# A change to a kernel

A Trainium2 kernel in raw Bass. Each change is traced through the code before it is run; then its result is given, and at the end why.

## The inputs

From the reference program:

~~~python
D_MODEL = 1024
BATCH = 1
SEQ = 256
DEPTH = 1
POOL_WIDTH = D_MODEL // 2
POOL_WINDOWS = (2, 4, 8, 16)
POOL_GROUPS = len(POOL_WINDOWS)
POOL_GC = POOL_WIDTH // POOL_GROUPS
HEAD_DIM = 64
ATTN_HEADS = (D_MODEL // 2) // HEAD_DIM
ATTN_WIDTH = ATTN_HEADS * HEAD_DIM
MOBA_BLOCK = 256
MOBA_TOPK = 3
QUERY_CHUNK = 64
ROPE_THETA = 500000.0
ROT_DIM = HEAD_DIM // 4
N_BRANCH = 2
IN_WIDTH = 2 * POOL_WIDTH + 4 * ATTN_WIDTH + N_BRANCH * D_MODEL
EPS = 1e-6
DEPTH_2 = 2
CHUNK = 64
Q_BLOCK = 128
N_HEADS_SB = 8
N_HEADS_DIFF = 4
N_HEADS_CHUNK = D_MODEL // HEAD_DIM
D_SB = N_HEADS_SB * HEAD_DIM
D_DIFF = N_HEADS_DIFF * 2 * HEAD_DIM
D_MIX = D_SB + D_DIFF
D_IN_EVEN = 3 * D_SB + 3 * D_DIFF
ROT_DIM_2 = HEAD_DIM // 4
LEFT_CHUNKS = 8
BAND = (LEFT_CHUNKS + 1) * CHUNK
REL_CLIP = 128
N_REL = 2 * REL_CLIP + 1
D_FF_DENSE = 2816
N_EXPERTS = 8
TOP_K = 2
D_FF_EXPERT = 3584
RMS_EPS = 1e-6
N_EVEN = (DEPTH_2 + 1) // 2
N_ODD = DEPTH_2 // 2
F32 = jnp.float32
DEPTH_3 = 2
def setup_inputs(seed=0):
    out = dict(first_inputs(seed))
    for name, value in second_inputs(seed + 1).items():
        if name != "x":
            out[name + "_2"] = value
    for name, value in third_inputs(seed + 2).items():
        if name != "x":
            out[name + "_3"] = value
    return out
def setup_inputs(seed=0):
    import zlib
    import numpy as np
    out = dict(_drawn_inputs(seed))
    spreads = {}
    factors = {'b_ada': 2.69,
     'ev_q_norm_2': 3.016,
     'od_attn_norm_2': 2.671,
     'od_q_norm_2': 3.609,
     'od_k_norm_2': 3.009,
     'nsa_pe_k_3': 64.0,
     'nsa_pe_v_3': 4.875,
     'norm_g_3': 3.029,
     'nsa_w_ck1_3': 4.294,
     'nsa_w_ck2_3': 4.076}
    for name, (base, spread) in spreads.items():
        noise = np.random.default_rng([zlib.crc32(name.encode()), seed]).standard_normal(out[name].shape)
        drawn = base * np.exp(spread * noise) if base else spread * noise
        out[name] = jnp.asarray(drawn.astype(out[name].dtype))
    for name, factor in factors.items():
        out[name] = (out[name] * factor).astype(out[name].dtype)
    return out
~~~

## The kernel

This version passes the check below. Parts that the changes do not touch are left out, as marked.

~~~python
from contextlib import ExitStack
import numpy as np
import concourse.bass as bass
from concourse import mybir
F32 = mybir.dt.float32
F32R = mybir.dt.float32r
BF16 = mybir.dt.bfloat16
I32 = mybir.dt.int32
ALU = mybir.AluOpType
ACT = mybir.ActivationFunctionType
AX = mybir.AxisListType
S = 256
TT = S // 128
D = 1024
KD = D // 128
# ... lines 16 to 23 left out
NEXP = 8
# ... lines 25 to 29 left out
CPAD = 32
# ... lines 31 to 56 left out
def shape_constants():
# ... lines 58 to 63 left out
    end = (np.arange(128) % CPAD) * 16 + 31
# ... lines 65 to 83 left out
def build(nc, t):
    ctx = ExitStack()
    with ctx:
# ... lines 87 to 90 left out
        X = sb("X", [128, TT, D])
        XTH = sb("XTH", [128, KD, S], F32R)
        XTL = sb("XTL", [128, KD, S], F32R)
        HTH = sb("HTH", [128, 4, S], F32R)
        HTL = sb("HTL", [128, 4, S], F32R)
        P = sb("P", [128, TT, 5120])
        QT = sb("QT", [128, 8, S])
        KT = sb("KT", [128, 8, S])
        O = sb("O", [128, TT, D])
# ... lines 100 to 116 left out
        stat = sb("stat", [128, 64])
# ... lines 118 to 122 left out
        bank = [ctx.enter_context(nc.psum_tensor(f"bank{b}", [128, 512], F32)) for b in range(8)]
        E = [scr[:, 384 * i:384 * i + 384] for i in range(3)]
        E_KEYS, E_COLS = KT[:, 4:6, :].rearrange("p a s -> p (a s)")[:, 0:384], P[:, 0, 512:896]
        PT = [scr[:, 1152:1536], scr[:, 1536:1920]]
        RW = scr[:, 0:KD * NEXP].rearrange("p (k e) -> p k e", e=NEXP)
# ... lines 128 to 141 left out
        def kcols(w, c0, n, k0=0, nk=KD):
# ... lines 143 to 153 left out
        in1_order = [1024, 1536, 2048, 0, 512, 2560, 3072, 3584, 4096, 4608]
# ... lines 155 to 188 left out
        NF = len(ff)
        c_gate, c_up, c_down = [None] * NF, [None] * NF, [None] * NF
        for f, (c0, n) in enumerate(ff):
# ... lines 192 to 195 left out
        c_in3 = [cols(w["od_w_qkv_2"], 512 * i, 512) for i in range(6)]
# ... lines 197 to 239 left out
        consumed = sem("consumed")
# ... lines 241 to 244 left out
        def beyond(n, count):
            end = n + 1
# ... lines 247 to 258 left out
        const_set = sem("const_set")
# ... lines 260 to 264 left out
        proj_act = sem("proj_act")
        tall_set, tall_turned = sem("tall_set"), sem("tall_turned")
        scored, maxed, exped, turned, copied, valued, grouped = (
            sem(x) for x in ("scored", "maxed", "exped", "turned", "copied", "valued", "grouped"))
        base = {"turn": 0, "turn_act": 0, "turn_dve": 0, "proj_act": 0, "unit": 0, "group": 0}
        class Transposes:
            def __init__(self, items, split=False, banks=(4, 5, 6, 7)):
                self.banks = banks
                self.items, self.n, self.split = items, -(-len(items) // 2), split
                self.b, self.ba, self.bd = base["turn"], base["turn_act"], base["turn_dve"]
                self.na = self.n if split else (self.n + 1) // 2
                self.nd = self.n if split else self.n // 2
                base["turn"] += self.n
                base["turn_act"] += self.na
                base["turn_dve"] += self.nd
            def pe(self, pe, ready=lambda i: None, first=0, end=None):
                for i in range(first, self.n if end is None else end):
                    ready(i)
                    if i >= 4 and self.split:
                        pe.wait_ge(turn_dve, self.bd + i - 3)
                    elif i >= 4:
                        pe.wait_ge(turn_dve if i % 2 else turn_act, (self.bd if i % 2 else self.ba) + (i - 4) // 2 + 1)
                    for j, (src, _, _) in enumerate(self.items[2 * i:2 * i + 2]):
                        for tt in range(TT):
                            last = nc.tensor.transpose(self.at(i)[:, j * S + tt * 128:j * S + tt * 128 + 128],
                                                       src(tt), ident[:, :])
                    last.then_inc(turn_ready, 1)
            def act(self, act, first=0, end=None):
                for i in range(first, self.n if end is None else end, 1 if self.split else 2):
                    act.wait_ge(turn_ready, self.b + i + 1)
                    for j, (_, dest, scale) in enumerate(self.items[2 * i:2 * i + 2]):
                        last = nc.scalar.activation(dest[0] if self.split else dest, self.at(i)[:, j * S:j * S + S],
                                                    ACT.Copy, scale=1.0 if scale is None else scale)
                    last.then_inc(turn_act, 1)
            def dve(self, dve, first=0, end=None):
                for i in range(first if self.split else 1, self.n if end is None else end, 1 if self.split else 2):
                    if self.split:
                        dve.wait_ge(turn_act, self.ba + i + 1)
# ... lines 303 to 316 left out
            def wait(self, eng):
                eng.wait_ge(turn_act, self.ba + self.na)
                if self.nd:
                    eng.wait_ge(turn_dve, self.bd + self.nd)
            def wait_tiles(self, eng, n):
                eng.wait_ge(turn_dve, self.bd + -(-n // 2))
        class HeadTransposes:
            def __init__(self, queries, keys):
                self.groups = [(False, *q) for q in queries] + [(True, *k) for k in keys]
                self.n = len(self.groups)
                self.b, self.ba, self.bd = base["turn"], base["turn_act"], base["turn_dve"]
                self.na, self.nd = (self.n + 1) // 2, self.n // 2
                base["turn"] += self.n
                base["turn_act"] += self.na
                base["turn_dve"] += self.nd
            def pe(self, pe, first=0, end=None):
                for i in range(first, self.n if end is None else end):
                    key, srcs, _, _ = self.groups[i]
                    if i >= 4:
                        pe.wait_ge(turn_dve if i % 2 else turn_act, (self.bd if i % 2 else self.ba) + (i - 4) // 2 + 1)
                    for j, src in enumerate(srcs):
                        for tt in range(TT):
                            at_ = j * S + (1 - tt if key else tt) * 128
                            last = nc.tensor.transpose(bank[4 + i % 4][:, at_:at_ + 128], src(tt), ident[:, :])
                    last.then_inc(turn_ready, 1)
            def act(self, act, first=0, end=None):
                for i in range(first, self.n if end is None else end, 2):
                    key, _, dest, how = self.groups[i]
                    src = bank[4 + i % 4][:, :]
                    act.wait_ge(turn_ready, self.b + i + 1)
                    nc.scalar.activation(dest, src, ACT.Copy, scale=how).then_inc(turn_act, 1)
            def dve(self, dve, first=0, end=None):
                for i in range(first + 1, self.n if end is None else end, 2):
                    key, _, dest, how = self.groups[i]
                    src = bank[4 + i % 4][:, :]
                    dve.wait_ge(turn_ready, self.b + i + 1)
                    nc.vector.tensor_scalar(dest, src, how, None, ALU.mult).then_inc(turn_dve, 1)
            def wait(self, eng):
                eng.wait_ge(turn_act, self.ba + self.na)
                eng.wait_ge(turn_dve, self.bd + self.nd)
            def wait_queries(self, eng):
                eng.wait_ge(turn_act, self.ba + 2)
                eng.wait_ge(turn_dve, self.bd + 2)
        def three(out, x, wt, k, start, stop, check=False):
            nc.tensor.matmul(out, x[0], wt[0][:, k, :], start=start, stop=False, skip_group_check=check)
# ... lines 362 to 374 stand in the diff
                steps += [(c, part) for c in range(by_parts, len(self.jobs)) for part in range(len(self.jobs[c][0]))]
                for c, part in steps:
                    chunks, width, _, _ = self.jobs[c]
                    if part == 0 and c in beside:
                        beside[c]()
                    if part == 0 and c >= max(2, by_parts):
                        pe.wait_ge(proj_act, self.ba + c - 1)
# ... lines 382 to 385 left out
                    if c == self.narrow:
# ... lines 387 to 411 left out
            def turn_columns(self, pe, n):
                width = self.jobs[self.narrow][1]
                pe.wait_ge(tall_set, n)
                for tt in range(TT):
                    last = nc.tensor.transpose(self.narrow_tokens(tt), self.tall[:, tt * 128:tt * 128 + 128],
                                               ident[0:width, 0:width])
                last.then_inc(tall_turned, 1)
            def narrow_act(self, act, n):
                _, width, dest, func = self.jobs[self.narrow]
                act.wait_ge(tall_turned, n)
                for tt in range(TT):
                    last = nc.scalar.activation(dest(tt), self.narrow_tokens(tt), func,
                                                scale=stat[:, self.scale + tt:self.scale + tt + 1])
                last.then_inc(proj_act, 1)
            def act(self, act, beside={}, during={}):
                for c, (chunks, width, dest, func) in enumerate(self.jobs):
# ... lines 428 to 431 left out
                    if c == self.narrow:
                        nc.scalar.activation(self.tall, bank[2 * c % 4][0:width, 0:S], ACT.Copy).then_inc(tall_set, 1)
# ... lines 434 to 441 left out
            def dve(self, dve, beside={}, during={}):
                for c, (chunks, _, _, _) in enumerate(self.jobs):
                    split_until(dve, beyond(chunks[-1][0], SPLIT - 1))
                    if c in during:
                        during[c]()
                    if c in beside:
                        dve.wait_ge(proj_act, self.ba + c + 1)
                        beside[c]()
            def wait(self, eng):
                eng.wait_ge(proj_act, self.ba + len(self.jobs))
        class OutProduct:
            def __init__(self, chunks, lhs, outs=None, part_ps=None):
                self.chunks, self.lhs = chunks, lhs
                self.outs, self.part_ps = outs or (lambda half, tt: bank[2 * tt + half]), part_ps or out_ps
# ... lines 456 to 487 left out
            def wait(self, eng):
                used(eng, self.chunks[-1][0])
        class Attention:
            def __init__(self, units, dv, bias, finish, pe_mask=None, bias_ready=None, fourth=E_COLS, spare_ready=None):
                self.spare_ready = spare_ready
                self.units, self.dv, self.bias, self.finish = units, dv, bias, finish
                self.pe_mask, self.bias_ready = pe_mask, bias_ready
                self.E = E + [fourth]
                self.G = 512 // dv
                self.u, self.g = base["unit"], base["group"]
                base["unit"] += len(units)
                base["group"] += len(units) // self.G
            def score_bank(self, i):
                return bank[(2 if i // 2 == 1 else 4) + i % 2]
            def scores(self, pe, p):
# ... lines 503 to 518 left out
            def turn(self, pe, j):
                pe.wait_ge(exped, self.u + j + 1)
                if j >= 2:
                    pe.wait_ge(copied, self.u + j - 1)
                for c in range(3):
                    last = nc.tensor.transpose(bank[6 + j % 2][:, c * 128:c * 128 + 128],
                                               self.E[j % 4][:, c * 128:c * 128 + 128], ident[:, :])
                last.then_inc(turned, 1)
            def weigh(self, pe, j):
                g, uu = j // self.G, j % self.G
                pe.wait_ge(copied, self.u + j + 1)
                if uu == 0 and g >= 2:
                    pe.wait_ge(grouped, self.g + g - 1)
                v, p, o = self.units[j][2], PT[j % 2], slice(uu * self.dv, (uu + 1) * self.dv)
                nc.tensor.matmul(bank[g % 2 * 2][:, o], p[:, 0:128], v(0), start=True, stop=True,
                                 skip_group_check=True)
                nc.tensor.matmul(bank[g % 2 * 2 + 1][:, o], p[:, 128:256], v(1), start=True, stop=False,
# ... lines 536 to 557 stand in the diff
                        act.wait_ge(grouped, self.g + g - 1)
                    for t0, (a, n) in enumerate(((0, 128), (128, 256))):
                        e = self.E[i % 4][:, a:a + n]
                        last = nc.scalar.activation(e, e, ACT.Exp, bias=nmax[:, i % 4, t0:t0 + 1], scale=-1.0,
                                                    accum_out=rs[:, g % 2, t0, uu:uu + 1])
                    last.then_inc(exped, 1)
            def highest(self, dve, i):
                if self.bias_ready:
                    self.bias_ready(dve, i)
                dve.wait_ge(scored, self.u + i + 1)
                if i >= 4:
                    dve.wait_ge(turned, self.u + i - 3)
                for t0, (a, n) in enumerate(((0, 128), (128, 256))):
                    last = nc.vector.tensor_tensor_reduce(out=self.E[i % 4][:, a:a + n], in0=self.score_bank(i)[:, a:a + n],
                                                          in1=self.bias(i, t0), scale=1.0, scalar=3.0e38,
                                                          op0=ALU.add, op1=ALU.min,
                                                          accum_out=nmax[:, i % 4, t0:t0 + 1])
                last.then_inc(maxed, 1)
            def copy(self, dve, j):
                dve.wait_ge(turned, self.u + j + 1)
# ... lines 578 to 584 stand in the diff
                    p = (g + 1) * G // 2 + 2
                    due[p] = (g, (0,) if p < N - 2 else (0, 1))
                    if p < N - 2:
# ... lines 588 to 594 stand in the diff
                    for a in range(2):
                        if 1 <= p <= N:
                            self.copy(dve, 2 * (p - 1) + a)
                    if early and p == N:
                        early()
# ... lines 600 to 605 left out
            def wait(self, eng):
                eng.wait_ge(grouped, self.g + len(self.units) // self.G)
# ... lines 608 to 619 left out
        def head(h, first=0, key=None):
            rows = slice(64 * (h % 2), 64 * (h % 2) + 64)
            return QT[rows, first + h // 2, :], KT[rows, first + (h // 2 if key is None else key), :]
        def xt_dest(k):
            return XTH[:, k, :], XTL[:, k, :]
        def normed(gain, of=None):
            src = O if of is None else of
            return [(lambda tt, k=k: src[:, tt, k * 128:k * 128 + 128], xt_dest(k), gain and col(gain[0], gain[1] + k))
                    for k in range(KD)]
        xt = lambda kt, tt: (XTH[:, kt, tt * 128:tt * 128 + 128], XTL[:, kt, tt * 128:tt * 128 + 128])
        pcol = lambda c0, n: (lambda tt: P[:, tt, c0:c0 + n])
        ss_ready, ms_ready = sem("ss_ready"), sem("ms_ready")
        to_exp, exp_made, roped = sem("to_exp"), sem("exp_made"), sem("roped")
# ... lines 633 to 635 left out
        band_in, rel_in = sem("band_in"), sem("rel_in")
        ada_cols, ada_set, xn_set = sem("ada_cols"), sem("ada_set"), sem("xn_set")
# ... lines 638 to 644 stand in the diff
        BAND = O_FLAT[:, 0:1536].rearrange("p (g n) -> p g n", g=4)
        GRP = O_FLAT[:, 1536:2048].rearrange("p (g n) -> p g n", g=4)
        C = vec[:, VEC_ROWS["c"][0]:VEC_ROWS["c"][0] + 8]
        ADA_SUM = {(kind, h): P[:, i, 512 * h:512 * h + 512] for i, kind in enumerate(("scale", "shift")) for h in range(2)}
# ... lines 649 to 658 left out
        TY1 = Transposes([(lambda tt, g=g: P[:, tt, g * 128:g * 128 + 128], xt_dest(g), col("pool_scale", g))
                                 for g in range(4)], split=True, banks=(4, 5))
        up_used, up_ps = sem("up_used"), sem("up_ps")
        UP1 = OutProduct(c_pup, xt, lambda half, tt: bank[(2 * tt + half + 2) % 4], up_ps)
# ... lines 663 to 675 left out
        def halves_out(chunks, scale=None):
# ... lines 677 to 680 left out
        def plain_finish(get):
            def finish(dve, g, tiles_):
# ... lines 683 to 685 left out
                if 1 in tiles_:
                    last.then_inc(grouped, 1)
# ... lines 688 to 701 left out
        A1 = Attention([(*head(h), values(2048 + 64 * h, 64)) for h in range(8)], 64, masked,
# ... lines 703 to 712 left out
        def diff_finish(dve, g, tiles_):
# ... lines 714 to 721 left out
            last.then_inc(grouped, 1)
            dve.wait_ge(grouped, A2.g + g + 1)
# ... lines 724 to 732 left out
        A2 = Attention([(*head(u, first=4), values(2560 + 128 * (u // 2), 128)) for u in range(8)], 128,
# ... lines 734 to 743 left out
        def gate_bank(f, tt):
            return bank[4 + 2 * tt] if f else bank[tt]
# ... lines 746 to 752 stand in the diff
        def rel_ready(dve, i):
            if i == 0:
                dve.wait_ge(rel_set, 4)
        A4 = Attention([(*head(h), values(2048 + 64 * h, 64)) for h in range(16)], 64, rel_bias,
                       plain_finish(lambda: A4), bias_ready=rel_ready)
        TO4, OUT4 = halves_out(c_out3)
# ... lines 759 to 761 left out
        rw_in, r_hi, r_lo, lg_sum, lg_out = (sem("router_" + x) for x in ("in", "hi", "lo", "sum", "out"))
        RH, RL = (x[:, 0, 0:KD * NEXP].rearrange("p (k e) -> p k e", e=NEXP) for x in (HTH, HTL))
# ... lines 764 to 812 left out
        T6 = Transposes(normed(("norm3", 0), X), split=True)
        FX = O[:, :, 768:784]
        FA = O[:, :, 784:800]
        FC = O[0:16, 0, 512:768]
        P6 = Project([(c_in4[0], 512, pcol(0, 512), ACT.Copy), (c_f, 16, lambda tt: FX[:, tt, :], ACT.Copy)]
                     + [(c_in4[i], 512, pcol(512 * i, 512), ACT.Copy) for i in range(1, 6)]
                     + [(c_z4[i], 512, pcol(3072 + 512 * i, 512), ACT.Silu) for i in range(2)], xt, scale=0,
                     narrow=1, tall=O[0:16, 1, 0:256])
        TQ6 = HeadTransposes(query_pairs(0, 8, 0, -0.125), key_pairs(1024, 8, 0))
# ... lines 822 to 834 left out
        def gate6(dve):
            dve.wait_ge(grouped, A6.g + 1)
            gate_half(dve, g6, 0)
        A6 = Attention([(*head(h), values(2048 + 64 * h, 64)) for h in range(16)], 64, c_bias,
                       plain_finish(lambda: A6), pe_mask=mask_past, bias_ready=c_ready)
        g6 = sem("g6")
        TO6, OUT6 = halves_out(c_out4)
        T7 = Transposes(normed(("norm3", 8), X), split=True)
        P7 = Project([(c_in5[i], 512, pcol(in5_order[i], 512), ACT.Copy) for i in range(5)]
                     + [(c_g5, 48, pcol(2560, 48), ACT.Sigmoid)]
                     + [(c_z5[i], 512, pcol(3072 + 512 * i, 512), ACT.Silu) for i in range(2)], xt, scale=0,
                     narrow=5, tall=scr[0:48, 1664:1920])
# ... lines 847 to 963 left out
        def roots(act, view):
            counts["act_root"] = counts.get("act_root", 0) + 1
            act.wait_ge(ss_ready, counts["act_root"])
            nc.scalar.activation(view, view, ACT.Sqrt).then_inc(ms_ready, 1)
# ... lines 968 to 982 left out
        def square(act, tt, src, col0=0, to=1):
# ... lines 984 to 991 left out
        def late_tiles(pe, seam, T):
            pe.wait_ge(x_half, 4 * seam + 3)
            return lambda: T.pe(pe, halves_ready(pe, seam), 2)
# ... lines 995 to 1001 left out
        def add_to_x(dve, seam, last_part, T, before=lambda: None, beside=lambda: None, outs=lambda half, tt: bank[2 * tt + half]):
# ... lines 1003 to 1035 left out
        def head_sums(dve, c0):
            for tt in range(TT):
                last = nc.vector.tensor_tensor(O[:, tt, :], P[:, tt, c0:c0 + D], P[:, tt, c0:c0 + D], ALU.mult)
            link(dve, last)
            for tt in range(TT):
                last = nc.vector.tensor_reduce(stat[:, 16 + 16 * tt:32 + 16 * tt],
                                               O[:, tt, :].rearrange("p (h d) -> p h d", d=DH), AX.X, ALU.add)
            link(dve, last)
            counts["root"] = counts.get("root", 0) + 1
            nc.vector.tensor_scalar(stat[:, 16:48], stat[:, 16:48], 1.0 / DH, EPS, ALU.mult, ALU.add).then_inc(ss_ready, 1)
        def head_norm(dve, c0, gains):
            dve.wait_ge(ms_ready, counts["root"])
            link(dve, nc.vector.reciprocal(stat[:, 16:48], stat[:, 16:48]))
            for tt in range(TT):
                v = P[:, tt, c0:c0 + D].rearrange("p (h d) -> p h d", d=DH)
                last = nc.vector.tensor_tensor(v, v, stat[:, 16 + 16 * tt:32 + 16 * tt].unsqueeze(2).to_broadcast([128, 16, DH]),
                                               ALU.mult)
            link(dve, last)
            for tt in range(TT):
                for h, n, name in gains:
                    v = P[:, tt, c0 + h * DH:c0 + (h + n) * DH].rearrange("p (h d) -> p h d", d=DH)
                    last = nc.vector.tensor_tensor(v, v, row(name).unsqueeze(1).to_broadcast([128, n, DH]), ALU.mult)
            link(dve, last)
# ... lines 1059 to 1126 left out
        def _(sp):
# ... lines 1128 to 1149 left out
            gate, up, down = (t[n][0] for n in ("od_we_gate_2", "od_we_up_2", "od_we_down_2"))
# ... lines 1151 to 1188 left out
        def _(pool):
# ... lines 1190 to 1306 left out
            for h0 in (0, 8):
                if h0:
                    TQ6.wait(pool)
# ... lines 1310 to 1313 left out
            pool.wait_ge(g6, 2)
# ... lines 1315 to 1327 left out
        def _(act):
# ... lines 1329 to 1334 left out
            for tt in range(TT):
                nc.scalar.activation(XN[:, tt, :], X[:, tt, :], ACT.Copy, scale=stat[:, tt:tt + 1]).then_inc(xn_set, 1)
# ... lines 1337 to 1339 left out
            def x_columns(i):
                act.wait_ge(turn_ready, T1.b + i + 1)
# ... lines 1342 to 1354 left out
            for k in range(4):
                nc.scalar.activation(ADA_PARTS[:, k, :], slot_ap(beside_sum[0], 4, 512)[:, k, :], ACT.Copy,
# ... lines 1357 to 1361 left out
            act.wait_ge(gate_zero, 1)
# ... lines 1363 to 1370 stand in the diff
            UP1.splits(act)
            AUP1.splits(act)
            act.wait_ge(gate_ps, 1)
            for half_ in range(2):
                nc.scalar.activation(GATE[:, 512 * half_:512 * half_ + 512], bank[half_][:, :], ACT.Copy).then_inc(gate_set, 1)
# ... lines 1376 to 1413 left out
            def first_logs():
                act.wait_ge(roped, 2)
# ... lines 1416 to 1433 left out
            for g in range(2):
                act.wait_ge(grouped, A2.g + g + 1)
# ... lines 1436 to 1446 left out
            with nc.allow_non_contiguous_dma(reason="eight columns"):
                act.dma_start(RW[:, :, :], t["od_router_2"][0].rearrange("(k p) e -> p k e", p=128)).then_inc(rw_in, 16)
# ... lines 1449 to 1455 left out
            for f, (c0, n) in enumerate(ff):
# ... lines 1457 to 1465 left out
                for tt in range(TT):
                    last = nc.scalar.activation(HTH[:, 0:n // 128, tt * 128:tt * 128 + 128],
                                                bank[5 + 2 * tt][:, 0:n].rearrange("p (k s) -> p k s", s=128), ACT.Copy)
                last.then_inc(ffn_Th, 1)
            DOWN[-1].splits(act)
# ... lines 1471 to 1481 stand in the diff
            OUT4[0].splits(act)
# ... lines 1483 to 1486 left out
            nc.scalar.activation(LGT, bank[0][0:NEXP, 0:S], ACT.Copy).then_inc(lg_out, 1)
            roots(act, stat[:, 0:2])
# ... lines 1489 to 1495 left out
            with act.Fori(0, tiles) as w:
                def hidden_hi(f):
                    act.wait_ge(m_T, w * CF + (f + 1))
                    nc.scalar.activation(MHT[f % 2][0], bank[4 + f % 2][:, :], ACT.Copy).then_inc(m_Th, 1)
# ... lines 1500 to 1520 left out
                nc.scalar.activation(MY[:, 0:512], bank[6][:, :], ACT.Copy, scale=MG).then_inc(m_ya, 1)
                moe_hi(act, w, [MOE_CHUNKS + 2])
            next_split[act.engine] = N0 + SPLIT
            norm_act(act, 4, T6)
            roots(act, stat[:, 0:2])
            scaled(act, "act_root")
            def forget():
                act.wait_ge(f_in, 1)
                link_act(act, nc.scalar.activation(FA, FX, ACT.Abs))
# ... lines 1530 to 1537 stand in the diff
            for i in range(2):
                OUT6[i].splits(act)
            norm_act(act, 5, T7)
            roots(act, stat[:, 0:2])
            scaled(act, "act_root")
            def block_hi(i, j):
# ... lines 1544 to 1546 left out
                nc.scalar.activation(XBH, block_tiles(i, j), ACT.Copy).then_inc(c_hi, 1)
# ... lines 1548 to 1550 left out
            def hidden_copy(i):
                act.wait_ge(c_hT, i + 1)
                nc.scalar.activation(CHT[i], bank[6 + i][:, 0:256], ACT.Copy).then_inc(c_hTh, 1)
# ... lines 1554 to 1584 left out
            nc.scalar.activation(X[:, 1, 0:512], O[:, 1, 0:512], ACT.Copy, scale=stat[:, 1:2]).then_inc(x_done, 1)
        @block.vector
        def _(dve):
            dve.wait_ge(vec_ready, 1)
            link(dve, nc.vector.tensor_copy(vec[:, 0:NVEC_IN], bank[7][:, 0:NVEC_IN]))
            dve.sem_inc(vec_set, 1)
            split_until(dve, 1)
            dve.wait_ge(ada_in, 16 * TT)
            dve.sem_inc(x_ready, TT)
# ... lines 1594 to 1599 left out
            for h in range(2):
# ... lines 1601 to 1616 left out
                for i in range(2 * h, 2 * h + 2):
                    dve.wait_ge(turn_act, T1.ba + i + 1)
# ... lines 1619 to 1629 left out
            def keys1():
                rope(dve, P[:, :, 1536:2048], cos0, sin0, 8, TT)
                dve.sem_inc(roped, 1)
            def pooled():
# ... lines 1634 to 1637 left out
                last.then_inc(d_copied, 1)
# ... lines 1639 to 1665 left out
                        link(dve, last)
                last.then_inc(cs_ang, 1)
# ... lines 1668 to 1675 stand in the diff
            TA1.dve(dve)
            for s, (stage, c0) in enumerate(((UP1, 3072), (AUP1, 4096))):
                stage.splits(dve)
                for i, (half, tt) in enumerate(PARTS):
# ... lines 1680 to 1683 left out
                    m = P[:, tt, c0 + half * 512:c0 + half * 512 + 512]
# ... lines 1685 to 1738 left out
            def rotate_heads():
# ... lines 1740 to 1742 left out
                dve.sem_inc(roped, 1)
# ... lines 1744 to 1757 left out
            dve.sem_inc(o2, 1)
# ... lines 1759 to 1765 left out
            for f, (c0, n) in enumerate(ff):
# ... lines 1767 to 1778 left out
                                                   bank[5 + 2 * tt][:, 0:n].rearrange("p (k s) -> p k s", s=128),
                                                   hi_part.bitcast(F32), ALU.subtract)
# ... lines 1781 to 1795 stand in the diff
            TO4[1].dve(dve)
            OUT4[0].splits(dve)
# ... lines 1798 to 1817 left out
            dve.sem_inc(picked, 1)
# ... lines 1819 to 1905 left out
            add_to_x(dve, 4, lambda: dve.wait_ge(m_s, 1), T6)
# ... lines 1907 to 1915 left out
            def forget_sums():
                dve.wait_ge(f_c, 1)
# ... lines 1918 to 1925 stand in the diff
            TO6[1].dve(dve)
# ... lines 1927 to 1939 left out
            def blocks(i, groups):
# ... lines 1941 to 1953 left out
                if groups[-1] == 3:
                    dve.wait_ge(c_A, 4 * i + 4)
                    dve.sem_inc(c_full, 1)
# ... lines 1957 to 1959 left out
            def doubled():
                twice([(1024, lambda tt: O[:, tt, 0:512]), (1280, lambda tt: O[:, tt, 512:1024])]).then_inc(roped, 1)
# ... lines 1962 to 1966 left out
            def value_blocks():
                rope(dve, P[:, :, 512:1024], cos0, sin0, 8, TT)
                dve.sem_inc(roped, 1)
# ... lines 1970 to 2067 left out
        def _(pe):
            pe.wait_ge(vec_in, 16)
            pe.wait_ge(const_set, N_CONST)
# ... lines 2071 to 2088 left out
            T1.pe(pe, lambda i: pe.wait_ge(vec_set, 2) if i == 3 else None)
# ... lines 2090 to 2093 left out
            def other_columns():
                T1.wait_tiles(pe, 4)
            def last_columns():
# ... lines 2097 to 2101 left out
            def heads1():
                pe.wait_ge(roped, 1)
                pe.wait_ge(proj_act, P1.ba + 3)
                TQ1.pe(pe)
            def differences():
                pe.wait_ge(band_in, 32)
                pe.wait_ge(proj_act, P1.ba + 4)
                TQ1.wait(pe)
# ... lines 2110 to 2116 left out
            def mixed_groups():
                pe.wait_ge(d_copied, 1)
                for tt in range(TT):
                    for g in range(4):
                        last = nc.tensor.matmul(bank[6 + tt][:, g * 128:g * 128 + 128],
# ... lines 2122 to 2132 stand in the diff
                TA1.pe(pe)
            UP1.pe(pe, operand=TY1, closes=True, late=attended, other_tokens=lambda: A1.wait(pe))
# ... lines 2135 to 2145 left out
            OUT1.pe(pe, operand=TM1, closes=True, between=early_tiles(pe, 0, T2), late=lambda: TM1.pe(pe, merged_ready, 2))
            def heads2():
                pe.wait_ge(proj_act, P2.ba + 4)
# ... lines 2149 to 2163 left out
            def first_sticks():
                TS2.wait(pe)
                stick_scores(range(4))
                pe.wait_ge(proj_act, P2.ba + 5)
# ... lines 2168 to 2191 left out
            pe.wait_ge(roped, 2)
# ... lines 2193 to 2229 left out
            for f, (c0, n) in enumerate(ff):
# ... lines 2231 to 2237 left out
                if f >= 1:
                    DOWN[f - 1].pe(pe, first=f == 1, last_=False,
                                   late=(lambda: turn_hidden_tiles(NF - 1)) if f == NF - 1 else None)
                if 0 < f < NF - 1:
# ... lines 2242 to 2253 stand in the diff
            late5 = late_tiles(pe, 3, T5)
            pe.wait_ge(r_lo, 1)
            pe.wait_ge(const_set, 11)
            for kt in range(KD):
# ... lines 2258 to 2261 left out
                for j, (r, x) in enumerate(((RH, XTH), (RL, XTH), (RH, XTL))):
# ... lines 2263 to 2345 left out
            late6 = late_tiles(pe, 4, T6)
            def forget_sums():
# ... lines 2348 to 2355 left out
            def queries6():
                pe.wait_ge(f_cc, 1)
                pe.wait_ge(proj_act, P6.ba + 3)
                TQ6.pe(pe, 0, 4)
# ... lines 2360 to 2376 stand in the diff
                        at_n = (n % 2) * S + tt * 128
                        last = nc.tensor.transpose(bank[4 + n // 2][:, at_n:at_n + 128], twice_o(n)(tt), ident[:, :])
# ... lines 2379 to 2389 left out
            def turn_hidden(i):
                pe.wait_ge(c_s, i + 1)
                pe.wait_ge(turn_dve if i else turn_act, TQ7.bd + 2 if i else TQ7.ba + 2)
# ... lines 2393 to 2395 left out
            def second_layer(i):
                pe.wait_ge(c_hTh, i + 1)
                wt = take(pe, c_ck2[i])
                for k in range(2):
                    for part in wt:
                        last = nc.tensor.matmul(bank[6 + i][:, 256:256 + DH], CHT[i][:, k * 128:k * 128 + 128],
                                                part[:, k, :].bitcast(F32), start=k == 0 and part is wt[0],
# ... lines 2403 to 2409 stand in the diff
            def turn_compressed():
# ... lines 2411 to 2430 left out
            P7.pe(pe, T7, {2: raw_blocks, 3: lambda: first_layer_part(0, 0), (3, 1): lambda: first_layer_part(0, 1),
                           4: turn_queries, (4, 1): lambda: (turn_hidden(0), first_layer_part(1, 0)),
# ... lines 2433 to 2439 stand in the diff
                pe.wait_ge(proj_act, P7.ba + 7 + tt)
# ... lines 2441 to 2446 left out
            A7.pe(pe, lambda a: (pe.wait_ge(g7, 1), TO7[0].pe(pe, first=a, end=a + 1)))
            TO7[0].wait(pe)
            OUT7[0].pe(pe, last_=False, late=lambda: (pe.wait_ge(g7, 2), TO7[1].pe(pe)))
            OUT7[1].pe(pe, first=False, operand=TO7[1], closes=True)
# ... lines 2451 to 2474 left out
~~~

## The check

Each version is built for the chip and then run in the instruction-level simulator with its race detector on. The run must end, and the outputs must be finite and agree with the reference within bounds. A version can fail by a data race, a semaphore race, a deadlock, NaN or inf, wrong values, a read of memory that it has not written, or a refusal by the build. The simulator fills memory that was never written with NaN and refuses most reads of bytes that still belong to an earlier tile.

## Change 1, to the kernel above

~~~diff
--- before.py
+++ after.py
@@ -362,13 +362,13 @@
             nc.tensor.matmul(out, x[0], wt[1][:, k, :], start=False, stop=False, skip_group_check=check)
             return nc.tensor.matmul(out, x[1], wt[0][:, k, :], start=False, stop=stop, skip_group_check=check)
         class Project:
-            def __init__(self, jobs, lhs, scale=None, narrow=None, tall=None, by_parts=0):
-                self.jobs, self.lhs, self.scale, self.by_parts = jobs, lhs, scale, by_parts
+            def __init__(self, jobs, lhs, scale=None, narrow=None, tall=None, by_parts=0, shift=0):
+                self.jobs, self.lhs, self.scale, self.by_parts, self.shift = jobs, lhs, scale, by_parts, shift
                 self.narrow, self.tall = narrow, tall
                 self.ba = base["proj_act"]
                 base["proj_act"] += len(jobs)
             def out(self, c, tt):
-                return bank[4 + tt if c == 2 and self.by_parts == 3 else (2 * c + tt) % 4]
+                return bank[4 + tt if c == 2 and self.by_parts == 3 else (2 * (c + self.shift) + tt) % 4]
             def pe(self, pe, operand, beside={}, late=None):
                 by_parts = self.by_parts
                 steps = [(c, part) for part in range(2) for c in range(by_parts)]
@@ -536,22 +536,27 @@
                                  skip_group_check=True)
                 nc.tensor.matmul(bank[g % 2 * 2 + 1][:, o], p[:, 256:384], v(0), start=False, stop=True,
                                  skip_group_check=True).then_inc(valued, 1)
-            def pe(self, pe, early=None, first=0):
+            def pe(self, pe, early=None, first=0, entered=None, ended=None, soon=0):
                 N = len(self.units) // 2
                 for p in range(N + 2):
+                    if entered and p == 1:
+                        entered()
                     if first <= p < N:
                         self.scores(pe, p)
+                    if ended and p == 2:
+                        ended()
                     for a in range(2):
                         if 1 <= p <= N:
                             self.turn(pe, 2 * (p - 1) + a)
                         if p >= 2:
                             self.weigh(pe, 2 * (p - 2) + a)
-                        if early and (p, a) in ((N, 1), (N + 1, 0)):
-                            if p == N:
+                        step = 2 * (p - N) + a - 1 + soon
+                        if early and step in (0, 1):
+                            if step == 0:
                                 pe.wait_ge(maxed, self.u + 2 * N)
-                            early(1 - a)
-            def act(self, act):
-                for i in range(len(self.units)):
+                            early(step)
+            def act(self, act, first=0, end=None):
+                for i in range(first, len(self.units) if end is None else end):
                     g, uu = i // self.G, i % self.G
                     act.wait_ge(maxed, self.u + i + 1)
                     if uu == 0 and g >= 2:
@@ -578,7 +583,7 @@
                 if j >= 2:
                     dve.wait_ge(valued, self.u + j - 1)
                 nc.vector.tensor_copy(PT[j % 2], bank[6 + j % 2][:, 0:384]).then_inc(copied, 1)
-            def dve(self, dve, early=None, gate=None):
+            def dve(self, dve, early=None, gate=None, first=0):
                 N, G = len(self.units) // 2, self.G
                 due = {}
                 for g in range(len(self.units) // G):
@@ -588,7 +593,7 @@
                         due[p + 1] = (g, (1,))
                 for p in range(N + 3):
                     for a in range(2):
-                        if p < N:
+                        if first <= p < N:
                             self.highest(dve, 2 * p + a)
                     if gate and p == N:
                         gate()
@@ -638,7 +643,7 @@
         gate_ready, gate_ps, gate_set = sem("gate_ready"), sem("gate_ps"), sem("gate_set")
         T1 = Transposes([(lambda tt, k=k: XN[:, tt, k * 128:k * 128 + 128], xt_dest(k), None) for k in range(KD)], split=True)
         P1 = Project([(c_in1[i], 512, pcol(in1_order[i], 512), {512: ACT.Silu, 2560: ACT.Silu}.get(in1_order[i], ACT.Copy)
-                       if in1_order[i] < 3072 else ACT.Sigmoid) for i in range(10)], xt, by_parts=3)
+                       if in1_order[i] < 3072 else ACT.Sigmoid) for i in range(10)], xt, by_parts=3, shift=1)
         TQ1 = HeadTransposes(query_pairs(1024, 4, 0, -0.125), key_pairs(1536, 4, 0))
         d_made, d_copied, y_made, y_gated = sem("d_made"), sem("d_copied"), sem("y_made"), sem("y_gated")
         O_FLAT = O[:, :, :].rearrange("p t n -> p (t n)")
@@ -746,7 +751,7 @@
         def up_bank(f, tt):
             return bank[5 + 2 * tt] if f else bank[2 + tt]
         T4 = Transposes(normed(("od_attn", 0), X), split=True)
-        P4 = Project([(c_in3[i], 512, pcol(512 * i, 512), ACT.Copy) for i in range(6)], xt, scale=0)
+        P4 = Project([(c_in3[i], 512, pcol(512 * i, 512), ACT.Copy) for i in range(6)], xt, scale=0, shift=1)
         TQ4 = HeadTransposes(query_pairs(0, 8, 0, -0.125), key_pairs(1024, 8, 0))
         def rel_bias(i, t0):
             return P[:, i // 8, 3072 + 256 * (i % 8):3072 + 256 * (i % 8) + 128 * (1 + t0)]
@@ -1363,8 +1368,8 @@
             act.dma_start(ADA_GATE[0:1, :], t["b_ada"][:, 2 * D:3 * D]).then_inc(gate_bias, 16)
             act.dma_start(BAND, t["band"]).then_inc(band_in, 16)
             act.dma_start(GRP, t["w_pool_grp"][0].rearrange("g c d -> c g d")).then_inc(band_in, 16)
-            P1.act(act, {3: lambda: TQ1.act(act)})
-            A1.act(act)
+            P1.act(act, {3: lambda: TQ1.act(act)}, {9: lambda: A1.act(act, 0, 4)})
+            A1.act(act, 4)
             TY1.act(act)
             TA1.act(act)
             act.dma_start(GAIN, t["g_final"].partition_broadcast(128)).then_inc(gfin_in, 16)
@@ -1471,11 +1476,13 @@
             norm_act(act, 2, T4)
             roots(act, stat[:, 0:2])
             scaled(act, "act_root")
-            P4.act(act, {2: lambda: roots(act, stat[:, 16:48]), 4: lambda: roots(act, stat[:, 16:48])})
-            TQ4.act(act)
-            act.wait_ge(rw_in, 16)
-            nc.scalar.activation(RH, RW[:, :, :], ACT.Copy).then_inc(r_hi, 1)
-            A4.act(act)
+            def keys4():
+                TQ4.act(act, 4)
+                act.wait_ge(rw_in, 16)
+                nc.scalar.activation(RH, RW[:, :, :], ACT.Copy).then_inc(r_hi, 1)
+            P4.act(act, {2: lambda: roots(act, stat[:, 16:48]), 4: keys4},
+                   {4: lambda: (roots(act, stat[:, 16:48]), TQ4.act(act, 0, 4)), 5: lambda: A4.act(act, 0, 4)})
+            A4.act(act, 4)
             TO4[0].act(act)
             split_until(act, c_out3[2][0] + 1)
             TO4[1].act(act)
@@ -1530,8 +1537,8 @@
                 link_act(act, nc.scalar.activation(FA, FA, ACT.Exp, scale=-1.0))
                 nc.scalar.activation(FA, FA, ACT.Ln, bias=1.0).then_inc(f_ln, 1)
             P6.act(act, {2: forget, 4: lambda: TQ6.act(act, 0, 4), 5: lambda: TQ6.act(act, 4)},
-                   {2: lambda: P6.narrow_act(act, 1)})
-            A6.act(act)
+                   {2: lambda: P6.narrow_act(act, 1), 8: lambda: A6.act(act, 0, 4)})
+            A6.act(act, 4)
             TO6[0].act(act)
             split_until(act, c_out4[2][0] + 1)
             TO6[1].act(act)
@@ -1668,8 +1675,10 @@
             P1.dve(dve, {0: lambda: rope(dve, P[:, :, 1024:1536], cos0, sin0, 8, TT), 1: keys1,
                          3: lambda: TQ1.dve(dve), 5: pooled, 6: angles, 7: pool_gated})
             dve.sem_inc(gate_ready, 1)
+            for i in range(4):
+                A1.highest(dve, i)
             P1.wait(dve)
-            A1.dve(dve, lambda: TY1.dve(dve))
+            A1.dve(dve, lambda: TY1.dve(dve), first=2)
             A1.wait(dve)
             last = nc.vector.tensor_tensor(O[:, :, 0:512], O[:, :, 0:512], P[:, :, 2560:3072], ALU.mult)
             last.then_inc(gated1, 1)
@@ -1781,15 +1790,19 @@
                 last.then_inc(ffn_Tl, 1)
             add_product(dve, 2, DOWN[-1], T4)
             rms(dve)
-            P4.dve(dve, {1: lambda: head_sums(dve, 0), 2: lambda: head_norm(dve, 0, [(0, 16, "od_q")]),
-                         3: lambda: head_sums(dve, 1024), 4: lambda: head_norm(dve, 1024, [(0, 16, "od_k")])})
-            dve.sem_inc(roped, 1)
-            P4.wait(dve)
-            TQ4.dve(dve)
+            def heads4(c0, name):
+                head_norm(dve, c0, [(0, 16, name)])
+                dve.sem_inc(roped, 1)
+            P4.dve(dve, {1: lambda: head_sums(dve, 0), 2: lambda: heads4(0, "od_q"), 3: lambda: head_sums(dve, 1024),
+                         4: lambda: TQ4.dve(dve, 4)},
+                   {4: lambda: (TQ4.dve(dve, 0, 4), heads4(1024, "od_k"))})
             dve.wait_ge(r_hi, 1)
             nc.vector.tensor_tensor(RL, RW[:, :, :], RH.bitcast(F32), ALU.subtract).then_inc(r_lo, 1)
             dve.wait_ge(r_lo, 1)
-            A4.dve(dve, lambda: TO4[0].dve(dve))
+            for i in range(4):
+                A4.highest(dve, i)
+            P4.wait(dve)
+            A4.dve(dve, lambda: TO4[0].dve(dve), first=2)
             A4.wait(dve)
             nc.vector.memset(stat[:, 60:61], 0.0).then_inc(p_free, 1)
             split_until(dve, c_out3[2][0] + 1)
@@ -1918,8 +1931,10 @@
                 nc.vector.tensor_copy(FC, bank[4][0:16, 0:S]).then_inc(f_cc, 1)
                 TQ6.dve(dve, 0, 4)
             P6.dve(dve, {1: forget_in, 2: forget, 4: forget_sums, 5: lambda: TQ6.dve(dve, 4)})
+            for i in range(4):
+                A6.highest(dve, i)
             P6.wait(dve)
-            A6.dve(dve, lambda: TO6[0].dve(dve), lambda: gate6(dve))
+            A6.dve(dve, lambda: TO6[0].dve(dve), lambda: gate6(dve), 2)
             A6.wait(dve)
             gate_half(dve, g6, 1)
             split_until(dve, c_out4[2][0] + 1)
@@ -2122,11 +2137,16 @@
                                                 scr[:, 256 * g + 128 * tt:256 * g + 128 * tt + 128], GRP[:, g, :], start=True,
                                                 stop=True, skip_group_check=True)
                 last.then_inc(y_made, 1)
-            P1.pe(pe, T1, {2: other_columns, (2, 0, 1): last_columns, 4: heads1, 6: differences, 8: mixed_groups})
-            P1.wait(pe)
-            TQ1.wait(pe)
+            def first_scores1():
+                TQ1.wait(pe)
+                pe.wait_ge(d_copied, 1)
+                A1.scores(pe, 0)
+                pe.wait_ge(proj_act, P1.ba + 9)
+                A1.scores(pe, 1)
+            P1.pe(pe, T1, {2: other_columns, (2, 0, 1): last_columns, 4: heads1, 6: differences, 8: mixed_groups, (9, 1, 0): first_scores1})
             pe.wait_ge(y_gated, 1)
-            A1.pe(pe, lambda a: TY1.pe(pe, first=a, end=a + 1))
+            A1.pe(pe, lambda a: TY1.pe(pe, first=a, end=a + 1), first=2,
+                  ended=lambda: P1.wait(pe))
             def attended():
                 pe.wait_ge(gated1, 1)
                 TY1.wait(pe)
@@ -2242,12 +2262,20 @@
                     turn_hidden_tiles(f)
             pe.wait_ge(ffn_Tl, NF)
             DOWN[-1].pe(pe, first=False, closes=True, between=early_tiles(pe, 2, T4))
-            P4.pe(pe, T4, late=late_tiles(pe, 2, T4))
-            P4.wait(pe)
-            pe.wait_ge(roped, 3)
-            TQ4.pe(pe)
-            TQ4.wait(pe)
-            A4.pe(pe, lambda a: (pe.wait_ge(grouped, A4.g + 1), TO4[0].pe(pe, first=a, end=a + 1)))
+            def queries4():
+                pe.wait_ge(roped, 3)
+                TQ4.pe(pe, 0, 4)
+            def keys4():
+                pe.wait_ge(roped, 4)
+                TQ4.pe(pe, 4)
+            def first_scores4():
+                TQ4.wait(pe)
+                A4.scores(pe, 0)
+                pe.wait_ge(proj_act, P4.ba + 5)
+                A4.scores(pe, 1)
+            P4.pe(pe, T4, {(4, 1): queries4, (5, 0, 1): keys4, (5, 1, 0): first_scores4}, late=late_tiles(pe, 2, T4))
+            A4.pe(pe, lambda a: (pe.wait_ge(grouped, A4.g + 1), TO4[0].pe(pe, first=a, end=a + 1)), first=2,
+                  ended=lambda: P4.wait(pe), soon=0)
             TO4[0].wait(pe)
             OUT4[0].pe(pe, last_=False, late=lambda: (A4.wait(pe), TO4[1].pe(pe)))
             OUT4[1].pe(pe, first=False, operand=TO4[1], closes=True, between=early_tiles(pe, 3, T5))
@@ -2360,17 +2388,21 @@
             def keys6():
                 pe.wait_ge(proj_act, P6.ba + 5)
                 TQ6.pe(pe, 4)
-            P6.pe(pe, T6, {(2, 1): lambda: P6.turn_columns(pe, 1), 4: forget_sums, 5: queries6, 6: keys6}, late6)
-            P6.wait(pe)
-            TQ6.wait(pe)
-            pe.wait_ge(const_set, 11)
-            A6.pe(pe, lambda a: (pe.wait_ge(g6, 1), TO6[0].pe(pe, first=a, end=a + 1)))
+            def first_scores6():
+                TQ6.wait(pe)
+                pe.wait_ge(const_set, 11)
+                A6.scores(pe, 0)
+                pe.wait_ge(proj_act, P6.ba + 8)
+                A6.scores(pe, 1)
+            P6.pe(pe, T6, {(2, 1): lambda: P6.turn_columns(pe, 1), 4: forget_sums, 5: queries6, 6: keys6, (8, 1, 0): first_scores6}, late6)
+            A6.pe(pe, lambda a: (pe.wait_ge(g6, 1), TO6[0].pe(pe, first=a, end=a + 1)), first=2,
+                  ended=lambda: P6.wait(pe))
             TO6[0].wait(pe)
             OUT6[0].pe(pe, last_=False, late=lambda: (pe.wait_ge(g6, 2), TO6[1].pe(pe)))
             OUT6[1].pe(pe, first=False, operand=TO6[1], closes=True, between=early_tiles(pe, 5, T7))
             late7 = late_tiles(pe, 5, T7)
             def raw_blocks():
-                pe.wait_ge(roped, 4)
+                pe.wait_ge(roped, 5)
                 T7.wait(pe)
                 for n in range(8):
                     for tt in range(TT):
@@ -2403,7 +2435,7 @@
                                                 stop=k == 1 and part is wt[1], skip_group_check=True)
                 last.then_inc(consumed, 1)
             def turn_queries():
-                pe.wait_ge(roped, 5)
+                pe.wait_ge(roped, 6)
                 pe.wait_ge(c_s, 1)
                 pe.wait_ge(c_full, 2)
                 TQ7.pe(pe, 0, 4)
@@ -2433,7 +2465,7 @@
                            5: lambda: (second_layer(0), first_layer_part(1, 1)),
                            6: lambda: (turn_hidden(1), turn_compressed()),
                            (6, 1): lambda: (P7.turn_columns(pe, 2), compressed_scores(), second_layer(1)), (7, 1): turn_weights}, late7)
-            pe.wait_ge(roped, 6)
+            pe.wait_ge(roped, 7)
             pe.wait_ge(q_Tc, 2)
             TQ7.pe(pe, 4)
             for tt in range(TT):
~~~

### Trace

1. Hunks in order.
 - `Project`: new `shift`; `out` becomes `(2 * (c + self.shift) + tt) % 4`, which moves banks 0-3.
 - `Attention.pe`: `first`, `entered`, `ended`, `soon`. `Attention.act`: `first`, `end`. `Attention.dve`: `first`.
 - P1 and P4: `shift=1`.
 - Act: `A1.act`, `A4.act`, `A6.act` are split at unit 4, the first four units run inside the projection; TQ4 is split at group 4.
 - DVE: `highest` for units 0-3 moves ahead of `P.wait`; `heads4` gives two `roped` increments where one stood.
 - PE: `first_scores1/4/6`, `queries4`, `keys4`; `P.wait` moves to `ended`.
 - `roped` waits 4, 5, 6 become 5, 6, 7.

2. Is the `early` arithmetic unchanged? Formerly (N,1) called `early(0)` and (N+1,0) called `early(1)`. Now p=N, a=1 gives step 0; p=N+1, a=0 gives 1; p=N+1, a=1 gives 2 and is skipped. With `soon=0` the two agree.

3. `roped`: PE waits for 2 before P4. The first `heads4` raises it to 3 (`queries4`), the second to 4 (`keys4`). P7's waits 5, 6, 7 replace 4, 5, 6. The counts agree in the printed lines.

4. P4 cross-waits.
 - DVE c=2 norms queries after act's first root, then `roped` is 3. c=3 runs `head_sums(1024)`.
 - Act's `during` 4 does the second root before `TQ4.act(act, 0, 4)`. PE emits groups 0-3 at (4,1), with no bank wait since i < 4. DVE's `during` 4 drains groups 1 and 3, then norms keys.
 - PE's keys at (5,0,1) wait on `roped` 4, then on query drains: i=6 needs `turn_act` ba+2, i=7 needs `turn_dve` bd+2. None depends on job 5's result, so no cycle appears in these waits.

5. Can act hang in `A4.act(act, 0, 4)` before draining job 5? It needs `maxed` 4, so `highest` 0-3, so `scored` 4. PE issues those scores at (5,1,0), after TQ4 and `proj_act` P4.ba+5. Act drained job 4 before entering `during` 5. The chain ends there. The dispatch of a three-part hook key and the split waits are left out; P1 already uses `(2, 0, 1)`.

6. Banks at the attention entry. P4 job 4 sits in (2*5)%4 = 2, so banks 2, 3; job 5 sits in 0, 1. Units 0, 1 score into 4, 5 after `TQ4.wait`; units 2, 3 score into 2, 3 after job 4 is drained. `weigh` writes 0, 1 only at p=2, after `ended` has waited for P4. P1 matches: c=8 in banks 2, 3, c=9 in 0, 1, and `turn` into 6, 7 follows `y_gated`. P6 without shift has c=7 in 2, 3 and c=8 in 0, 1; `proj_act` 8 covers jobs 0-7, the narrow job included, since its increment comes in `during` 2.

7. Do early `highest` calls overwrite live scratch?
 - E[0] is `scr[:, 0:384]`. `RW` is `scr[:, 0:64]`; act reads it before `r_hi`, DVE reads it before `r_lo`, and DVE waits on both before the four calls.
 - In P1 `mixed_groups` reads `scr` earlier on PE than the scores whose `scored` DVE awaits, and PE matmuls complete in program order.
 - For A4, E_COLS `P[:, 0, 512:896]` holds queries, already transposed before the scores. All three are ordered.

8. Skipped trips: with `first=2`, scores and `highest` for p=0 and 1 do not repeat, turns 0 and 1 still run at p=1, copies too. `A6.dve(..., lambda: gate6(dve), 2)` passes 2 as `first`. The exps resume at unit 4. Each unit is visited once.

9. Bank reuse inside P4: job c waits `proj_act` ba+c-1, so job 2 (banks 2, 3) waits for job 0, also in 2, 3. A uniform shift preserves that. The hard-coded `bank[2 * c % 4]` concerns narrow jobs only, and neither P1 nor P4 has one.

10. Entry of P4: jobs 0 and 1 have no `proj_act` wait, so who frees banks 2 and 3? The preceding product is `DOWN[-1]`. The default layout of both `OutProduct` and `add_to_x` is `bank[2 * tt + half]`: half 0 in banks 0, 2, half 1 in banks 1, 3. DVE adds these to X. `late_tiles(pe, 2, T4)` is evaluated before `P4.pe` runs and does `pe.wait_ge(x_half, 4 * seam + 3)`, only three of seam 2's four parts; the transposes of the last tiles are deferred into the returned lambda with `halves_ready`.

11. Which part may remain? T4's first two groups turn k 0-3, half 0, so both half-0 parts come first. For the old job 0 in banks 0, 1, a three-part wait frees exactly 0, 2 and 1 if (half 1, tt 0) is third. The fourth is then (half 1, tt 1), bank 3. With `shift=1`, job 0 goes to `(2 * 1 + tt) % 4`: tt=0 in bank 2, tt=1 in bank 3.

12. Does another wait order that write? X scaling is deferred (`scale=0`), so part 0 over k 0-3 need not await the whole norm. The wait on T4's early tiles covers DVE's low halves of k 0-3; it would cover the bank-3 read only if DVE did those after its fourth addition. The body of `add_to_x` is left out. Yet such an order would make the `+3` wait superfluous, and nothing else that job 0 touches needs it. The late lambda, which awaits the rest, serves k 4-7. PE can thus write bank 3 with `start=True` while DVE still reads the old product there. The Trainium skill's PSUM page says a TensorE write and a VectorE access to the same bank and quadrant must be guarded, because the hardware does not arbitrate.

13. P1 has no such seam; its first users of banks 2, 3 are in left-out lines. P6 keeps banks 0, 1 at its entry.

14. Weighing: counts, scratch, hand-over to attention and wait chains hold in the printed code. The fault candidate is P4's first job moved from banks 0, 1 to 2, 3 while the seam wait still fits 0, 1. The likely first failure is an unordered PSUM bank 3 access between PE's job 0 and DVE's last addition of the dense FFN. The doubt is the hidden order inside `add_to_x` and any other layout given to `DOWN`.

Verdict before the run: it fails with a data race (chance of passing: 42 in 100).

### Result

The version failed with a data race.

~~~text
PsumBankConflict: PSUM bank conflict (core 0): PE WRITE(bank3) and the earlier DVE READ(bank3) both use PSUM bank 3, partitions 0-31, and nothing orders them: the earlier instruction is DVE instruction #447 and engine PE is only synchronized with DVE instructions through #444.
Prior Instruction I-3600 : DVE TensorTensor wait:S[consumed]>=77 out=[dt.float32@X_set+1536:[[2048, 128], [1, 512]]] in=[dt.float32@bank3_set:[[512, 128], [1, 512]], dt.float32@X_set+1536:[[2048, 128], [1, 512]]] op=AluOpType.add  update:S[norm_half]++1
Current Instruction I-7729 :  PE Matmult out=[dt.float32@bank3_set:[[512, 128], [1, 512]]] in=[dt.float32r@WH_set+4096:[[6144, 128], [1, 512]], dt.float32r@XTH_set+128:[[2048, 128], [1, 128]]] start_tensor_calc=True stop_tensor_calc=False tile_size=(128, 128) tile_position=(0, 0) 
~~~

## Trying a fix

Steps 10 to 12 found it: DVE's add of `bank3` into X (offset 1536: tt 1, half 1), DVE #447, is unordered with PE, synchronized through #444, when job 0 writes `bank3`. The repair holds `P4` until that half is added; `shift=1` must stay for the early scores.

~~~diff
--- before.py
+++ after.py
@@ -2274,4 +2274,5 @@
                 pe.wait_ge(proj_act, P4.ba + 5)
                 A4.scores(pe, 1)
+            halves_ready(pe, 2)(2)
             P4.pe(pe, T4, {(4, 1): queries4, (5, 0, 1): keys4, (5, 1, 0): first_scores4}, late=late_tiles(pe, 2, T4))
             A4.pe(pe, lambda a: (pe.wait_ge(grouped, A4.g + 1), TO4[0].pe(pe, first=a, end=a + 1)), first=2,
~~~

`T4` group 2 transposes X columns 512 to 767 of both token tiles, so its readiness call must cover the add from `bank3`; called earlier, it orders that read before job 0. It adds no increment and repeats a wait already made inside `P4`. The body of `halves_ready` is left out, so the cover is only likely. Faults hidden in the entries of `A4` and `A6` remain possible, but their printed banks and counts agree. Chance of passing: 83 in 100.

The patched version passed the check.

The pass bears out the guess that `halves_ready(pe, 2)(2)` covers the last addition; its body is left out, and the patched version was not run on a chip. It cures the fault but also holds back job 0's first tt 0 product, though only the tt 1 write into bank 3 needs the wait. The products over k 4-7 follow the deferred transposes, which need that addition in any case.

## Why change 1 failed

The rule is the Trainium skill's PSUM page: a TensorE write and a VectorE read on one bank and quadrant must be guarded. That page reports an error status and wrong data, so a run on a chip could go wrong too (not run). Before the change, `pe.wait_ge(x_half, 4 * seam + 3)` sufficed because job 0 used banks 0 and 1.

The trace in hindsight. The forecast was right. Steps 10 to 12 decided it: the three-of-four wait set against job 0's new bank 3.

Step 6 says "`weigh` writes 0, 1 only at p=2". Taken literally that is false: p=2 is the first such trip, and units 0-7 of a 64-wide attention write those banks on p=2 to p=5. The conclusion stands, since `ended` runs before the first.

Steps 11 and 12 rested on the left-out part order and the left-out body of `add_to_x`. The message settles what mattered: nothing ordered bank 3's addition before job 0's write. On step 13's open point, PE runs P1 before P4, and the failing run got past P1's shifted banks with no conflict reported. The patched version passed the whole check, so no second fault showed behind the first.

To carry over. When a change rotates the PSUM banks of a stage, check which banks each entry wait frees: a wait on three of four parts by itself protects only a first job that stays out of the fourth part's bank; a job that writes that bank needs another wait that covers the fourth part.
